# A change to a kernel

A Trainium2 kernel in Tile. Each change is traced through the code before it is run; then its result is given, and at the end why.

## The inputs

From the reference program:

~~~python
D_MODEL = 2048
BATCH = 1
SEQ = 512
DEPTH = 1
MEM_LEN = 256
ROPE_THETA = 500000.0
EPS = 1e-6
Q_BLOCK = 128
NEG = -1e30
NSA_HEADS = 16
NSA_KV_HEADS = 4
NSA_HPG = NSA_HEADS // NSA_KV_HEADS
NSA_DK = 96
NSA_DV = 64
NSA_ROT = NSA_DK // 4
CMP_BLOCK = 32
CMP_STRIDE = 16
SEL_BLOCK = 64
SEL_TOPK = 16
WINDOW = 512
MLA_HEADS = 16
MLA_NOPE = 64
MLA_ROPE = 32
MLA_DV = 64
MLA_Q_RANK = 512
MLA_KV_RANK = 256
XA_HEADS = 4
XA_DIM = 128
D_FF = 4 * D_MODEL
SPLITS = (NSA_HEADS * NSA_DK,
          NSA_KV_HEADS * NSA_DK, NSA_KV_HEADS * NSA_DV,
          NSA_KV_HEADS * NSA_DK, NSA_KV_HEADS * NSA_DV,
          NSA_KV_HEADS * NSA_DK, NSA_KV_HEADS * NSA_DV,
          NSA_HEADS * 3,
          MLA_Q_RANK, MLA_KV_RANK, MLA_ROPE,
          D_MODEL, D_MODEL)
D_IN = (NSA_HEADS * NSA_DK + 3 * NSA_KV_HEADS * (NSA_DK + NSA_DV) + NSA_HEADS * 3
        + MLA_Q_RANK + MLA_KV_RANK + MLA_ROPE + 2 * D_MODEL)
kernel_name = 'hybrid_nsa_mla_gated_block'
~~~

The reference program's inputs, by name, type and shape:

~~~text
x: float32 [1, 512, 2048]
mem: float32 [1, 256, 2048]
g_mix: float32 [1, 2048]
w_in: float32 [1, 2048, 8400]
cmp_pos_k: float32 [1, 32, 96]
cmp_w1_k: float32 [1, 3072, 96]
cmp_w2_k: float32 [1, 96, 96]
cmp_pos_v: float32 [1, 32, 64]
cmp_w1_v: float32 [1, 2048, 64]
cmp_w2_v: float32 [1, 64, 64]
mla_g_q: float32 [1, 512]
mla_w_uq: float32 [1, 512, 1536]
mla_g_kv: float32 [1, 256]
mla_w_uk: float32 [1, 256, 1024]
mla_w_uv: float32 [1, 256, 1024]
w_o_nsa: float32 [1, 1024, 2048]
w_o_mla: float32 [1, 1024, 2048]
w_out: float32 [1, 2048, 2048]
g_xattn: float32 [1, 2048]
g_mem: float32 [1, 2048]
xa_wq: float32 [1, 2048, 512]
xa_wkv: float32 [1, 2048, 1024]
xa_wo: float32 [1, 512, 2048]
g_mlp: float32 [1, 2048]
w_ff1: float32 [1, 2048, 8192]
w_ff2: float32 [1, 8192, 2048]
g_final: float32 [2048]
~~~

## The kernel

This version passes the check below. Parts that the changes do not touch are left out, as marked.

~~~python
from collections import deque
from contextlib import ExitStack
import numpy as np
import concourse.bass as bass
import concourse.tile as tile
from concourse import mybir
F32 = mybir.dt.float32
F32R = mybir.dt.float32r
AF = mybir.ActivationFunctionType
OP = mybir.AluOpType
S, D, DFF, MEM = 512, 2048, 8192, 256
KT = D // 128
EPS = 1e-6
# ... lines 14 to 37 left out
def _rope(dim):
    inv = (1.0 / (np.float32(THETA) ** (np.arange(0, dim, 2, dtype=np.float32) / np.float32(dim)))).astype(np.float32)
    ang = np.arange(S, dtype=np.float32)[:, None] * inv[None, :]
    c, s = np.cos(ang), np.sin(ang)
    cc = np.concatenate([c, c], 1).reshape(4, 128, dim).transpose(1, 0, 2)
    ss = np.concatenate([-s, s], 1).reshape(4, 128, dim).transpose(1, 0, 2)
    return cc.reshape(128, -1), ss.reshape(128, -1)
# ... lines 45 to 67 left out
def _units(a):
    u = {}
    w = a["w_in"][0].reshape(KT, 128, -1)
    def cols(lst):
# ... lines 72 to 75 left out
    for c, parts in enumerate(CHUNKS):
        ch["P", c] = cols([(O_PART[nm] + i * n, n) for nm, i in parts for n in [part_cols(nm)]])
    ch["M", 0] = cols([(O_CQ, NC_M[0])])
    ch["M", 1] = cols([(O_CQ + NC_M[0], NC_M[1])])
# ... lines 80 to 86 left out
    feat("ga", w[:, :, O_GA:O_GA + D], KT)
    feat("gb", w[:, :, O_GB:O_GB + D], KT)
# ... lines 89 to 96 left out
    feat("wn", a["w_o_nsa"][0].reshape(8, 128, D), KT)
    feat("wm", a["w_o_mla"][0].reshape(8, 128, D), KT)
    wo = a["w_out"][0].reshape(KT, 128, 2, D // 2)
# ... lines 100 to 107 left out
    xo = a["xa_wo"][0].reshape(4, 128, D)
# ... lines 109 to 122 left out
    f2 = a["w_ff2"][0].reshape(DFF // 128, 128, 2, D // 2)
# ... lines 124 to 146 left out
class Slots:
    def __init__(self, pool, name, n, cols):
        self.pool, self.name, self.cols = pool, name, cols
        self.free, self.of, self.low = deque(range(n)), {}, n
        self.lent, self.out = deque(), {}
    def get(self):
        i = self.free.popleft()
        t = self.pool.tile([128, self.cols], F32, name=f"{self.name}{i}")
        self.of[id(t)] = (i, t)
        self.low = min(self.low, len(self.free))
        return t
# ... lines 158 to 163 left out
    def put(self, t):
        if id(t) in self.out:
            self.lent.append(self.out.pop(id(t)))
        else:
            self.free.append(self.of.pop(id(t))[0])
# ... lines 169 to 173 left out
class Stream:
    RAW, HLB = 2, 3
    def __init__(self, k, dram, order, info):
        self.k, self.dram, self.order, self.info = k, dram, order, info
        self.raw = [k.slots.get() for _ in range(self.RAW)]
        self.hl = [(k.slots.get(), k.slots.get()) for _ in range(self.HLB)]
        self.n = self.nd = self.ns = self.warm = 0
        self.log = []
        self.last = len([t for t in order if t[0] not in ("f1", "f2", "w2")]) if order else 0
# ... lines 183 to 193 left out
    def _split(self, upto):
        self.warm += 2
        upto = min(upto, self.warm)
        while self.ns < upto and self.ns < 2 * self.last:
            n, half = divmod(self.ns, 2)
# ... lines 199 to 206 left out
    def mid(self):
        if self.order is not None:
            self._split(2 * (self.n + self.HLB - 1))
    def prime(self, upto):
        if self.order is not None:
            self._dma(upto)
    def end(self):
        for t in [*self.raw, *(t for h in self.hl for t in h)]:
            self.k.slots.put(t)
    def get(self, tag):
        n = self.n
        self.n += 1
        if self.order is None:
            self.log.append(tag)
            return HL(*self.hl[0])
        assert self.order[n] == tag, (self.order[n], tag)
        self._split(2 * (n + self.HLB) - 1)
        c = self.info[tag][1]
        h, l = self.hl[n % self.HLB]
        return HL(h[:, :c], l[:, :c])
def merge(a, b, lead):
    t = sorted([((i + 0.5) / len(a), 0, f) for i, f in enumerate(a)]
               + [(lead + (1 - lead) * (i + 0.5) / len(b), 1, f) for i, f in enumerate(b)], key=lambda x: x[:2])
    return [f for _, _, f in t]
def drain(g):
    for _ in g:
        pass
class Side:
# ... lines 235 to 239 left out
    def add(self, g):
        self.q.append(g)
    def step(self):
        while self.q:
            if next(self.q[0], self) is not self:
# ... lines 245 to 247 left out
    def step_post(self):
        if self.post is not None and next(self.post, self) is self:
            self.post = None
    def end_post(self):
        while self.post is not None:
            self.starved = False
            self.step_post()
            if self.starved and not self.step():
                raise RuntimeError("no area is free")
    def run(self, n, post):
        if post and self.post is not None:
# ... lines 259 to 272 left out
class Layer:
    def __init__(self, tc, ctx, a, order, info):
# ... lines 275 to 278 left out
        self.sm = pool("small", 5)
# ... lines 280 to 292 left out
        self.slots = Slots(sp, "s", N_SLOTS, 1024)
# ... lines 294 to 298 left out
        self.smls = self.slots.get()
        self.sml = self.smls[:, 768:768 + M_N]
        self.rbc = cp.tile([128, 512], F32, name="rbc")
        c = self.cst
        self.ident, self.ones = c[:, C_ID:C_ID + 128], c[:, C_ONE:C_ONE + 1]
        self.PP = cp.tile([128, 2560], F32, name="PP")
        self.P = [self.PP[:, 1280 * i:1280 * i + 1280] for i in range(2)]
        self.pi = self.pti = 0
        self.prev = None
        self.side = Side()
    def mm(self, ps, a, b, first, last):
        t = self.nc.tensor
        t.matmul(ps, a.hr, b.hr, start=first, stop=False)
        t.matmul(ps, a.hr, b.lr, start=False, stop=False)
        t.matmul(ps, a.lr, b.hr, start=False, stop=last)
    def split(self, o, src, scale=None):
        nc = self.nc
        if scale is None:
            nc.scalar.copy(o.hr, src)
            nc.vector.tensor_sub(o.lr, src, o.hi)
        else:
            nc.scalar.activation(o.hr, src, AF.Copy, scale=scale)
            nc.vector.scalar_tensor_tensor(o.lr, src, scale, o.hi, op0=OP.mult, op1=OP.subtract)
    def new_mm(self):
        return self.psmm.tile([128, 512], F32, name="mm")
    def new_st(self):
        return self.psst.tile([128, 512], F32, name="st")
    def new_o(self):
        return self.pso.tile([128, 512], F32, name="o")
    def slot_hl(self, rows=128, n=512):
        t = self.slots.get()
        h = HL(t[:rows, :n], t[:rows, 512:512 + n])
        h.slot = t
        return h
    def put(self, *hs):
        for h in hs:
            t = h.slot if isinstance(h, HL) else h
            (self.pairs if id(t) in self.pairs.of else self.slots).put(t)
# ... lines 337 to 348 stand in the diff
        nc.vector.scalar_tensor_tensor(out, t, 1.5, r, op0=OP.add, op1=OP.mult)
        return out
    def col_stats(self, acc, name, nt=4):
        ps = self.new_st()
        for t in range(nt):
            self.nc.tensor.matmul(ps[:, t:t + 1], acc[:, t * 128:t * 128 + 128], self.ones,
                                  start=True, stop=True)
        return self.rsqrt(ps[:, :nt], nt, D, name)
    def bcast(self, r, out, nt=4):
        ps = self.new_st()
        for t in range(nt):
            self.nc.tensor.matmul(ps[:, t * 128:t * 128 + 128], r[:, t:t + 1].to_broadcast([128, 128]), self.ident,
                                  start=True, stop=True)
        self.nc.scalar.copy(out, ps[:, :nt * 128])
    def sumsq(self, src, k, sq, acc):
        nc = self.nc
        if k == 0:
            nc.scalar.activation(acc, src, AF.Square)
        else:
            nc.scalar.activation(sq, src, AF.Square)
            nc.gpsimd.tensor_add(acc, acc, sq)
    def rope(self, v, n, off, dim, cb, sb, tt):
        nc = self.nc
        h = dim // 2
        c = self.cst[:, cb + tt * dim:cb + (tt + 1) * dim][:, None, :].to_broadcast([128, n, dim])
        s = self.cst[:, sb + tt * dim:sb + (tt + 1) * dim]
        t1, t2 = (self.tp.tile([128, 128], F32, name=f"rp{i}")[:, :n * dim].rearrange("p (n d) -> p n d", n=n)
                  for i in range(2))
        x = v[:, :, off:off + dim]
        nc.gpsimd.tensor_mul(t1, x, c)
        nc.gpsimd.tensor_mul(t2[:, :, :h], x[:, :, h:], s[:, None, :h].to_broadcast([128, n, h]))
        nc.gpsimd.tensor_mul(t2[:, :, h:], x[:, :, :h], s[:, None, h:].to_broadcast([128, n, h]))
        nc.gpsimd.tensor_add(x, t1, t2)
    def Rv(self, tt, n):
        return self.R[tt // 2][:, (tt % 2) * 512:(tt % 2) * 512 + n]
    def heads_T(self, n, take):
        for v in range(n):
            while not self.slots.free:
# ... lines 387 to 396 left out
    def chunk(self, name, c, ncols, evac, rate, nk=16, per=2, xs=None, on_k=None, by_term=False):
        xs = xs or self.X
        ps = [self.new_mm()[:, :ncols] for _ in range(4)]
# ... lines 400 to 439 left out
    def soft(self, ps, p, mask, sc, mx, sm):
        nc = self.nc
        nc.vector.tensor_tensor_reduce(p, ps, mask, -sc, 3e38, OP.add, OP.min, mx)
        nc.scalar.activation(p, p, AF.Exp, bias=mx, scale=-1.0, accum_out=sm)
    def scores(self, item):
# ... lines 445 to 448 left out
        mx, sm, r = (self.sm.tile([128, 4], F32, name=n) for n in ("mx", "sm", "r"))
        q, k, gate, cgate = item["q"], item["k"], item.get("gate"), item.get("cgate")
        if cgate:
            item["Pc"] = self.pc.tile([128, 4, 32], F32, name="pc")
            cmx, csm, cr = (self.sm.tile([128, 4], F32, name=n) for n in ("cmx", "csm", "cr"))
        mem = item.get("mem")
        def norm(p, ri, g):
            nc.vector.tensor_scalar(p, p, ri, g, op0=OP.mult, op1=OP.mult if g is not None else OP.bypass)
        def at(i):
            return (256 * i, 256) if mem else (64 * i * (i + 1), (i + 1) * 128)
        def step(i):
            if i >= 0:
                o, n = at(i)
# ... lines 462 to 467 left out
                elif i < 3:
# ... lines 469 to 475 left out
                self.soft(ps, P[:, o:o + n], mask, SC_XA if mem else SC_ATT, mx[:, i:i + 1], sm[:, i:i + 1])
# ... lines 477 to 479 left out
            if i < 3:
                j = i + 1
                o, n = at(j)
                nc.vector.reciprocal(r[:, j:j + 1], sm[:, j:j + 1])
                if cgate and i < 0:
                    nc.vector.reciprocal(cr, csm)
# ... lines 486 to 492 left out
    def values(self, item):
# ... lines 494 to 513 left out
        def pv(kt):
            first, last = item["first"] and kt == nkt - 1, item["last"] and kt == 0
            if first:
# ... lines 517 to 520 left out
            if mem:
                self.mm(o, v, h, first, last)
            else:
                nc.tensor.matmul(o, v, h.hr, start=first, stop=False, skip_group_check=True)
# ... lines 525 to 565 left out
    def start(self):
        nc, a = self.nc, self.a
        first = self.sm.tile([128, 4], F32, name="mx")
        zero = self.sm.tile([128, 4], F32, name="sm")
        nc.gpsimd.memset(zero, 0.0)
        nc.gpsimd.memset(first, 0.0)
        nc.scalar.activation(first, first, AF.Copy, scale=first[:, 0:1])
        ps = self.new_st()
        for _ in range(ZEROS):
            nc.tensor.matmul(ps[:, :128], zero[:, 0:1].to_broadcast([128, 128]), zero[:, 0:1].to_broadcast([128, 128]),
                             start=True, stop=True)
        self.X = [self.slot_hl() for _ in range(KT)]
        self.xraw, self.xslots = self.halves(8)
        self.R = [self.slots.get() for _ in range(2)]
        self.xg = self.R[0]
# ... lines 581 to 602 left out
    def xsplit(self, k):
        g = self.gains[:, G_MIX + k:G_MIX + k + 1] if k else self.xg[:, 512 + G_MIX:512 + G_MIX + 1]
        self.split(self.X[k], self.xof(k), g)
# ... lines 606 to 613 left out
    def proj(self):
        nc = self.nc
        kh, kl, self.vc2 = (self.pairs.get() for _ in range(3))
# ... lines 617 to 640 left out
        for c, parts in enumerate(CHUNKS):
            n = sum(part_cols(nm) for nm, _ in parts)
            def evac(tt, ps, n=n, raw=c == 0):
                if raw:
                    nc.scalar.copy(self.Rv(tt, n), ps)
                else:
                    nc.scalar.activation(self.Rv(tt, n), ps, AF.Copy, scale=self.rx[:, tt:tt + 1])
# ... lines 648 to 654 left out
    def proj_post(self, c):
        nc = self.nc
        at, o = {}, 0
        for nm, i in CHUNKS[c]:
            at.setdefault(nm, []).append((i, o))
            o += part_cols(nm)
        nh = sum(len(at.get(nm, ())) for nm in ("q", "kc", "ks", "kw"))
        g = at["vs"][0][0] if "vs" in at else None
        if g is not None:
# ... lines 664 to 668 left out
        for tt in range(4):
            r = self.Rv(tt, 512)
            if c == 0:
                nc.vector.tensor_scalar(r, r, self.rx[:, tt:tt + 1], None, op0=OP.mult)
            self.rope(r[:, :96 * nh].rearrange("p (n d) -> p n d", n=nh), nh, 0, ROT_A, C_CA, C_SA, tt)
            if "g" in at:
                x, o = self.G[:, tt, :], at["g"][0][1]
                nc.scalar.activation(x, r[:, o:o + 48], AF.Tanh, scale=0.5)
                nc.vector.tensor_scalar(x, x, 0.5, 0.5, op0=OP.mult, op1=OP.add)
            if g is not None:
                for w, nm in enumerate(("vs", "vw")):
                    o, e = w * 512 + tt * 128, at[nm][0][1]
# ... lines 681 to 683 left out
        if "vc" in at:
            for tt in range(4):
                self.to_compress(at, tt)
# ... lines 687 to 690 left out
        for nm, x in (("q", None), ("ks", 1), ("kw", 2)):
            for i, o in at.get(nm, ()):
# ... lines 693 to 705 left out
        if c == 1:
            self.side.add(cmp)
        if c in READY:
            h0, h1 = READY[c]
            g = h0 // 4
            def start():
                if g == 0:
                    self.pt = [self.slot_hl() for _ in range(LAG + 1)]
# ... lines 714 to 716 left out
            self.side.add(self.attend(self.nsa_items(g, range(h0, h1)), start if h0 % 4 == 0 else None))
    def to_compress(self, at, tt):
# ... lines 719 to 723 left out
        if "kc" in at:
            ps = self.new_st()
            for i, o in at["kc"]:
# ... lines 727 to 731 left out
        g0 = at["vc"][0][0]
        for i, o in at["vc"]:
# ... lines 734 to 740 left out
    def compress(self):
# ... lines 742 to 745 left out
        for i in range(2):
            at = lambda x: self.phases(x)[:, :, 130 * i:130 * i + 1]
# ... lines 748 to 750 left out
            nc.scalar.copy(at(k.hr), pk)
            nc.vector.tensor_sub(at(k.lr), pk, at(k.hi))
            nc.scalar.copy(at(vh.bitcast(F32R)), pv)
            nc.vector.tensor_sub(at(vl.bitcast(F32R)), pv, at(vh))
# ... lines 755 to 786 left out
        for _ in range(3):
            yield
        for nm, d, w2c in (("k", 96, M_W2K), ("v", 64, M_W2V)):
            acc = self.new_o()
            for _ in range(4):
                p0, w, used = ready.popleft()
                for n, _ in enumerate(self.cmp_taps(nm, p0, w, acc)):
# ... lines 794 to 802 left out
            bias = hs[:d, 640:641]
            nc.vector.tensor_add(bias, y[:, 0:1], y[:, 126:127])
            f3 = lambda x: x.rearrange("p (g c) -> p g c", g=4)
            x, t, hh = (f3(hs[:d, 128 * i:128 * i + 128])[:, :, :31] for i in range(3))
            nc.vector.tensor_scalar(x, y[:, 2:126].rearrange("p (c g) -> p g c", g=4), bias, None, op0=OP.add)
            nc.scalar.activation(t, x, AF.Square)
            nc.vector.tensor_scalar(t, t, 0.044715, 1.0, op0=OP.mult, op1=OP.add)
            nc.vector.tensor_mul(t, t, x)
            nc.scalar.activation(t, t, AF.Tanh, scale=float(np.sqrt(2.0 / np.pi)))
            nc.vector.scalar_tensor_tensor(hh, t, 1.0, x, op0=OP.add, op1=OP.mult)
            nc.vector.tensor_scalar(hh, hh, 0.5, None, op0=OP.mult)
            hh = hs[:d, 256:384]
            for _ in range(5):
# ... lines 816 to 831 left out
    def cmp_taps(self, nm, p0, w, acc):
        t = self.nc.tensor
        def mm(o, a, b, first=False):
            t.matmul(o, a, b, start=first, stop=False, skip_group_check=True)
        for i in range(8):
            late, q = divmod(p0 + i, 16)
            run = slice(132 * q + 6 * late, 132 * q + 6 * late + 126)
            o = slice(2 * late, 2 * late + 126)
            first = p0 + i == 0
            if nm == "k":
                wp, b = w[:96, 96 * i:96 * i + 96], self.kc[:96, run]
                mm(acc[:96, o], wp.hr, b.hr, first)
# ... lines 844 to 846 left out
            else:
                mm(acc[:, o], w[:, i, :], self.vc2.bitcast(F32R)[:, run], first)
                if i % 2:
                    yield
    def nsa_items(self, g, heads):
        kp, ks, kw, vs = self.grp[g]
        vr, vcr = vs.bitcast(F32R), self.vcc.bitcast(F32R)
        its = []
        for h in heads:
            gate = [lambda i, c=3 * h + b: self.G[:, i, c:c + 1] for b in range(3)]
            q, last = self.q[h], h % 4 == 3
            its.append({"q": q, "k": ks, "gate": gate[1], "cgate": self.G[:, :, 3 * h], "first": True, "last": False,
                        "v": lambda kt: vcr[:, g, :] if kt == 4 else vr[:, kt * 128:kt * 128 + 128]})
            its.append({"q": q, "k": kw, "gate": gate[2], "first": False, "last": True,
# ... lines 861 to 866 left out
    def proj_m(self, rate):
# ... lines 868 to 871 left out
        def evac(c):
            def f(tt, ps):
                nc.scalar.activation(self.Rv(tt, NC_M[c]), ps, AF.Copy, scale=self.rx[:, tt:tt + 1])
            return f
        def post(c):
            for tt in range(4):
                r = self.Rv(tt, 512)
                sq = self.gst
                n = 384 if c == 0 else 128
                nc.scalar.activation(sq[:, :n], r[:, :n], AF.Square, accum_out=self.ssq[:, 4 * c + tt:4 * c + tt + 1])
                if c:
                    nc.scalar.activation(sq[:, 128:384], r[:, 128:384], AF.Square, accum_out=self.ssk[:, tt:tt + 1])
# ... lines 884 to 899 left out
            if c:
                nc.vector.tensor_add(self.ssq[:, :4], self.ssq[:, :4], self.ssq[:, 4:])
                self.rq = self.rsqrt(self.ssq[:, :4], 4, 512, "rq")
                self.rkv = self.rsqrt(self.ssk, 4, 256, "rkv")
# ... lines 904 to 906 left out
    def gate(self, i, rate):
        nc = self.nc
        ps = self.ft("ga" if i < KT else "gb", i % KT, self.X, rate)
        nc.vector.tensor_mul(self.gst, ps, self.rbc)
        nc.scalar.activation(self.gst, self.gst, AF.Tanh, scale=0.5)
        nc.scalar.dma_start(self.d_g[i], self.gst)
    def mla_q(self, q, rate):
        nc = self.nc
        out = []
        def evac(tt, ps):
            nc.scalar.activation(self.Rv(tt, 384), ps, AF.Copy, scale=self.rq[:, tt:tt + 1])
# ... lines 918 to 925 left out
    def mla_kv(self, q, rate):
# ... lines 927 to 930 left out
        def evac(tt, ps):
# ... lines 932 to 934 left out
            nc.scalar.activation(r[:, :, :64], p[:, 0], AF.Copy, scale=sc)
            nc.gpsimd.tensor_copy(r[:, :, 64:], self.Rv(tt, 512)[:, None, 416:448].to_broadcast([128, 4, 32]))
            hi, lo = vv[:, :, tt, :64], vv[:, :, tt, 64:]
            nc.scalar.activation(hi.bitcast(F32R), p[:, 1], AF.Copy, scale=sc)
            nc.vector.scalar_tensor_tensor(lo.bitcast(F32R), p[:, 1], sc, hi, op0=OP.mult, op1=OP.subtract)
# ... lines 940 to 942 left out
    def mla_items(self, q, qs, ks, vs):
        its = []
        vr = vs.bitcast(F32R)
        for j in range(4):
            its.append({"q": qs[j], "k": ks[j], "first": True, "last": True,
# ... lines 948 to 952 left out
    def mla(self, rate):
        gates = deque(range(2 * KT))
        def fill(n, r=rate):
            for _ in range(min(n, len(gates))):
# ... lines 957 to 964 left out
        for q in range(4):
            self.side.add(self.attend(self.mla_items(q, qs, ks, vs)))
# ... lines 967 to 974 left out
        self.put(*self.cpairs, *self.R)
        self.N = []
        self.n_load = self.load_o(self.d_nsa, self.N)
        while gates:
            fill(1, T["rl"])
            for _ in range(2):
# ... lines 981 to 983 left out
        self.put(*self.X)
# ... lines 985 to 994 left out
    def mix(self):
# ... lines 996 to 998 left out
        self.rp = [self.pairs.get() for _ in range(4)]
# ... lines 1000 to 1006 left out
        self.side.add(self.flush())
        for d in range(KT):
            ps = self.ft("wn", d, N, 2.0)
            nc.vector.scalar_tensor_tensor(self.RES[d], st[d % 4], 1.0, ps, op0=OP.add, op1=OP.mult)
# ... lines 1011 to 1016 left out
            if d >= 3:
                for _ in range(2):
# ... lines 1019 to 1026 left out
        for d in range(KT):
            ps = self.ft("wm", d, M)
            g = st[d % 4]
            nc.vector.scalar_tensor_tensor(g, g, 1.0, ps, op0=OP.add, op1=OP.mult)
# ... lines 1031 to 1042 left out
    def mem_load(self):
        nc = self.nc
        self.MX = []
        self.mslots = [self.slots.get() for _ in range(8)]
# ... lines 1047 to 1063 left out
    def mem_kv(self):
# ... lines 1065 to 1074 left out
        last = None
# ... lines 1076 to 1081 left out
        ps = [self.new_mm() for _ in range(2)]
# ... lines 1083 to 1090 left out
        for i in range(2):
            nc.scalar.activation(self.vf[:, i * 512:i * 512 + 512], ps[i], AF.Copy, scale=self.rm[:, i:i + 1])
        self.put(t, self.macc_slot, *self.mslots)
    def to_features(self, d, ps):
        for t in range(4):
            self.nc.tensor.transpose(ps[:, t * 128:t * 128 + 128],
                                     self.R[t, d // 8][:, d % 8 * 128:d % 8 * 128 + 128], self.ident)
        return ps
    def xq_in(self, d, ps):
        i = {8: 0, 10: 1, 0: 2, 2: 3, 4: 4}.get(d - d % 2)
        if i is None:
# ... lines 1102 to 1111 left out
    def cross(self, rate, out):
        nc = self.nc
        self.pt = [self.slot_hl() for _ in range(LAG + 1)]
        tmp, sl = self.halves(2)
        self.oX = [self.slot_hl() for _ in range(4)]
        ks, vs = ((self.slots.get(), self.slots.get()) for _ in range(2))
        K, V = HL(*ks), HL(*vs)
        ps = [self.new_mm() for _ in range(4)]
        for m in range(24):
# ... lines 1121 to 1127 left out
            if h == 2:
# ... lines 1129 to 1132 left out
                if k == 14:
                    self.rx2 = out.rstd(range(4), "rx2")
                    out.finish()
                    warm = self.sm.tile([128, 4], F32, name="mx")
                    nc.scalar.activation(warm, self.rx2, AF.Exp, scale=-1.0)
# ... lines 1138 to 1140 left out
        for n, (h, at) in enumerate(((0, 1), (1, 1), (2, 1), (3, 0), (3, 1))):
            w = self.W.get(("xq", at, h if at else 3))
            for i in range(8):
                k = i if at else 8 + i
                self.mm(ps[h], w[:, 128 * i:128 * i + 128], self.HG[k], at == 0 and i == 0, at == 1 and i == 7)
                self.side.run(rate, False)
                if i == 3:
                    self.W.mid()
                    if wait:
                        self.side.add(wait.popleft())
                if n == 0 and i == 4:
                    self.bcast(self.rx2, self.rbc)
            if at == 0:
# ... lines 1154 to 1158 left out
            wait.append(self.attend([{
                "mem": True, "q": q, "k": K[:, h * 256:h * 256 + 256], "first": True, "last": True,
                "v": lambda kt, h=h: V[:, kt * 512 + h * 128:kt * 512 + h * 128 + 128],
                "fin": lambda O, h=h: self.split(self.oX[h], O), "done": lambda q=q: self.put(q)}]))
        self.put(*[h for h in self.HG if h.slot is not None], self.kf, self.vf)
        self.put(*self.rp)
        for _ in range(N_PAIRS):
# ... lines 1166 to 1168 left out
        for f in range(4):
            ps = [self.new_mm() for _ in range(4)]
            for h in range(2):
                w = self.W.get(("xo", f, h))
                for kk in range(2):
                    k = 2 * h + kk
                    if f == 0 and k == 3:
                        self.side.drain()
                        self.put(*self.pt, *ks, *vs, *sl)
                        self.slots.lend(self.PP[:, :1024], self.PP[:, 1024:2048])
                    for t in range(4):
                        self.mm(ps[t], self.oX[k][:, 128 * t:128 * t + 128], w[:, 512 * kk:512 * kk + 512],
                                k == 0, k == 3)
                        if f == 0 and k == 0 and t == 2:
                            self.side.add(wait.popleft())
                            self.side.add(self.flush())
                        if f == 0 and k < 3:
                            self.side.run(2.0, False)
                        if f and 0 < k < 3 and t % 2:
                            mlp.x_in(4 * f + 2 * k - 6 + t // 2, self.new_st())
                        if k == 3:
                            r = mlp.row(t, f)
                            nc.vector.tensor_add(r, ps[t], r)
                    if f and k == 0:
                        for t in range(4 if f < 3 else 2):
                            mlp.square(t, f - 1)
                    if f == 2 and k > 1 or f == 3 and k < 2:
                        mlp.res_out((k - 2) % 4)
                    if f == 1 and k == 3:
                        mlp.loads(4)
                    if f == 2 and k == 3 or f == 3 and k < 3:
                        mlp.ahead((k + 1) % 4)
                    if kk == 0:
                        self.W.mid()
        self.put(*self.oX)
        self.W.end()
        return mlp
class Mlp:
    USE = ((0, (0, 0), 1), (1, (1, 1), 1), (0, (0, 1), -1), (1, (0, 1), 1), (0, (1, 1), -1), (1, (0, 0), 1),
           (0, (1, 0), 1))
    FIRST = (True, True, False, False, False, True, False)
    SIDE = ((0, 0), None, None, None, None, (0, 1), (1, 1))
# ... lines 1211 to 1216 stand in the diff
        self.S, self.sums, self.m = {}, {}, None
        self.nl = self.nh = self.no = 0
        self.units = 4 * (self.NP + 7 * self.CH)
    def __init__(self, k):
        self.begin(k)
        self.jobs, self.turned = deque(), deque()
        self.R = k.R
        self.us, self.usl = k.halves(4)
        self.sq = k.rbc
        self.nu = 0
        self.cols = k.PP[:, 2048:]
        self.A = {(t, h): [k.slots.plain() for _ in range(2)] for t in range(2) for h in range(2)}
    def x(self, d, t):
        return self.A[t, d // 8][d // 4 % 2][:, d % 4 * 256:d % 4 * 256 + 256]
# ... lines 1231 to 1237 stand in the diff
        if n in (0, 3, 5):
            t = self.k.slots.plain()
            self.nc.sync.dma_start(t, src)
            if n == 0:
                self.chain[j] = t
            elif n == 3:
                self.third[j] = t
        else:
            t = (self.third if n == 4 else self.chain)[j]
            self.nc.gpsimd.dma_start(t, src, accum_op=OP.add)
        self.raw[i] = t
    def high(self, i):
        t = HL(self.k.slots.get(), self.k.slots.get())
        self.nc.scalar.copy(t.hr, self.raw[i])
        self.hl[i] = t
# ... lines 1253 to 1263 stand in the diff
        self.loads(min(i + 2, n))
        while self.nh < min(i + 2, n):
            self.high(self.nh)
            self.nh += 1
        while self.no < min(i + 1, n):
            self.low(self.no)
            self.no += 1
        self.loads(min(i + 2 + LOADS, n))
    def block(self, c, a):
        if c < self.CH:
            t = self.k.slots.plain()
# ... lines 1275 to 1285 stand in the diff
        if n == 1:
            v.tensor_sub(o, A[1, 0][h], A[1, 1][h])
        elif n == 2:
            v.tensor_sub(o, self.m[h], A[0, 0][h])
        elif n == 3:
            v.tensor_add(o, self.m[h], A[0, 1][h])
# ... lines 1292 to 1298 stand in the diff
            if p < 7:
                if h == 0:
                    self.sums[n] = [self.k.slots.plain() for _ in range(2)]
                self.add(n, h, self.sums[n][h])
                if h:
                    self.m = self.sums[n]
            t = self.sums[n][h]
        else:
            if n == 1:
                self.m = [self.k.slots.plain()]
            t = self.m[0]
            self.add(n, 0, t)
        x = HL(self.k.slots.get(), self.k.slots.get())
        self.nc.scalar.copy(x.hr, t)
        self.S[p, h] = (x, t)
# ... lines 1314 to 1324 stand in the diff
                put(self.A[1, 0][h])
            if p >= self.NP - 7:
                put(t)
    def ahead(self, step):
        if step < 2:
            self.stat(0, step)
            self.prep(step - 1)
        else:
            self.stat_low(0, step - 2)
            self.prep(step - 1)
    def run(self, out):
        k = self.k
        if self.W.order is None:
# ... lines 1338 to 1348 stand in the diff
            if n == 0:
                X = [k.new_mm() if p else k.new_st() for _ in range(nb)]
            if n in (1, 5):
                Y = [k.new_st() if p > 6 else k.new_mm() for _ in range(min(nb, 3))] + [k.new_o() for _ in range(nb - 3)]
            ps = (X, Y)[which]
            nh = 1 if p + 1 >= self.NP else 2
            for j in range(4):
                i = 4 * p + j
                self.copies()
                self.prep(i + AHEAD)
                if j == 0:
                    self.blocks(p + 1)
                if j == 1 and p in (self.NP - 9, self.NP - 7, self.NP - 5, self.NP - 3):
                    self.res_in((p - self.NP + 9) // 2)
                if j % 2 == 0 and j // 2 < nh:
                    self.stat(p + 1, j // 2)
                if j % 2 and j // 2 < nh:
# ... lines 1366 to 1373 stand in the diff
                        self.x_in(12 + 2 * j + d, k.new_mm())
                if p == 0 and j == 3:
                    self.square(2, 2)
                    self.square(3, 2)
                if p == 1:
                    self.square(j, 3)
                if p == 2 and j == 2:
# ... lines 1381 to 1395 stand in the diff
            if p < self.NP:
                S = self.S[p, j // 2][0]
                for i in range(2):
                    o = (2 * j + i) % 4 * 256 + 128 * t
                    self.mm(ps[t], S[:, o:o + 128], B[:, 512 * i:512 * i + 512], first and i == 0, last and i == 1)
            else:
                S, o = self.S[p, 0][0], 256 * j + 128 * t
                for i in range(2):
                    self.mm(ps[2 * t + i], S[:, o:o + 128], B[:, 512 * i:512 * i + 512], first, last)
        if 1 in ts:
            self.k.put(B.hi, B.lo)
            if j == 3 or j == 1 and p < self.NP:
                self.k.put(S.hi, S.lo)
    def mm(self, ps, a, b, first, last):
        m = self.nc.tensor.matmul
        m(ps, a.hr, b.hr, start=first, stop=False, skip_group_check=True)
        m(ps, a.hr, b.lr, start=False, stop=False, skip_group_check=True)
        m(ps, a.lr, b.hr, start=False, stop=last, skip_group_check=True)
    def use1(self, p, ps):
        nc, C = self.nc, self.C
        c, n = divmod(p, 7)
        _, blk, sign = self.USE[n]
        if n in (0, 1, 2, 6):
            C[blk] = self.k.slots.plain()
        for t in range(2):
            o = C[blk][:, 512 * t:512 * t + 512]
            if n < 3:
                nc.scalar.copy(o, ps[t])
                continue
            if n == 3:
                nc.vector.tensor_sub(o, ps[t], o)
            elif n == 4:
                nc.vector.tensor_sub(o, o, ps[t])
            elif n == 5:
                nc.vector.tensor_add(o, ps[t], o)
            r = self.r[:, 2 * blk[0] + t:2 * blk[0] + t + 1]
            nc.vector.tensor_scalar(o, ps[t] if n == 6 else o, 0.0, r, op0=OP.max, op1=OP.mult)
            nc.scalar.activation(o, o, AF.Square)
        if n in (4, 6):
            b = blk[1] if n == 4 else 0
            cs = [C.pop((t, b)) for t in range(2)]
# ... lines 1437 to 1443 stand in the diff
                if sign > 0:
                    self.nc.vector.tensor_add(r, ps[2 * t + j], r)
                else:
                    self.nc.vector.tensor_sub(r, r, ps[2 * t + j])
    def half(self):
        self.nu += 1
        return self.us[self.nu % 4]
    def x_in(self, d, ps):
        k, nc = self.k, self.nc
        ps, g = k.to_features(d, ps), k.gains[:, G_MLP + d:G_MLP + d + 1]
        nc.scalar.activation(self.x(d, 0), ps[:, :256], AF.Copy, scale=g)
        nc.vector.tensor_scalar(self.x(d, 1), ps[:, 256:], g, None, op0=OP.mult)
    def res_out(self, t):
        self.nc.sync.dma_start(self.k.d_r[t], self.R[t, 0])
        self.k.put(self.R.pop((t, 0)))
    def u_T(self, c, b, j, cs, last):
        k, nc = self.k, self.nc
        ps = k.new_st() if last and j < 3 else k.new_o()
        for t in range(4):
            o = t % 2 * 512 + j * 128
            nc.tensor.transpose(ps[:, t * 128:t * 128 + 128], cs[t // 2][:, o:o + 128], k.ident)
        if j == 3:
            k.put(*cs)
        self.turned.append((ps, k.d_u[c, b, :, :, j, :].rearrange("t p n -> p t n")))
    def copies(self):
        while self.turned:
            ps, d = self.turned.popleft()
            u = self.half()
            self.nc.scalar.copy(u, ps)
            self.nc.scalar.dma_start(d, u.rearrange("p (t n) -> p t n", t=2))
    def res_in(self, t):
        self.R[t, 0] = self.k.slots.plain()
# ... lines 1476 to 1519 stand in the diff
    def gain_rows(self):
        k, nc = self.k, self.nc
# ... lines 1522 to 1551 stand in the diff
    def __init__(self, k):
        self.begin(k)
        self.R = k.R = {}
        k.rp.append(k.pairs.get())
        k.slots.lend(k.PP[:, :1024], k.PP[:, 1024:2048], k.rp[4][:, :1024], k.rp[4][:, 1024:2048])
        self.own = k.slots.get()
        self.sq, self.cols = self.own[:, :512], self.own[:, 512:]
        self.rows = deque((t, b) for a, b in ((0, 0), (1, 1), (0, 1), (1, 0)) for t in (2 * a, 2 * a + 1))
    def finish(self):
        self.k.put(self.own)
    def tiles(self, t):
        return t.rearrange("p (k n) -> p k n", k=4)
    def blocks(self, p):
        if p < 7 * self.CH:
            c = p // 7
            self.A = {(t, h): [self.tiles(self.k.rp[2 * c + h][:, :2048])[:, :, 256 * t:256 * t + 256]]
                      for t in range(2) for h in range(2)}
    def stat(self, p, h):
        n = p % 7
        if self.SIDE[n]:
            t = self.A[self.SIDE[n]][0]
        else:
            if n == 1:
                self.mt = self.k.slots.plain()
                self.m = [self.tiles(self.mt)]
            t = self.m[0]
            self.add(n, 0, t)
        x = HL(self.k.slots.get(), self.k.slots.get())
        self.nc.scalar.activation(self.tiles(x.hr), t, AF.Copy, scale=0.5)
        self.S[p, h] = (x, t)
    def stat_low(self, p, h):
        x, t = self.S[p, h]
        self.nc.vector.scalar_tensor_tensor(self.tiles(x.lr), t, 0.5, self.tiles(x.hi), op0=OP.mult, op1=OP.subtract)
        if p % 7 == 4:
            self.k.put(self.mt)
    def ahead(self, step):
        if step == 2:
            self.blocks(0)
            self.stat(0, 0)
        if step == 3:
            self.stat_low(0, 0)
        self.prep(step - 1)
    def row_in(self):
        t, b = self.rows.popleft()
        self.R[t, b] = self.k.slots.get()
        self.nc.sync.dma_start(self.R[t, b], self.k.a["xr"][128 * t:128 * t + 128, 1024 * b:1024 * b + 1024])
    def run(self):
        k = self.k
        last = 7 * self.CH - 1
        k.HG = [None] * KT
        X = Y = None
        for p in range(last + 1):
            n = p % 7
            if n == 0:
                X = [k.new_st() for _ in range(3)] + [k.new_o()]
            if n in (1, 5):
                Y = [k.new_mm() for _ in range(4)]
            ps = (X, Y)[self.USE[n][0]]
            for j in range(4):
                self.prep(4 * p + j + AHEAD)
# ... lines 1612 to 1627 left out
            if last - 4 < p:
                a, b = self.USE[n][1]
                for t in range(2):
                    for q in range(2):
                        self.square(2 * a + t, 2 * b + q)
# ... lines 1633 to 1644 left out
def _host(inputs):
# ... lines 1646 to 1666 left out
    arrays = {
# ... lines 1668 to 1671 left out
        "wts": wts, "gf": np.ascontiguousarray(a["g_final"].reshape(1, D)), "cst": _consts(), "sml": sml,
# ... lines 1673 to 1676 left out
def kernel(**inputs):
# ... lines 1678 to 1683 left out
    aps["out"] = nc.dram_tensor("out_0_dram", (S, D), F32, kind="ExternalOutput").ap()
# ... lines 1685 to 1687 left out
    return r.results[0]["out_0_dram"].reshape(1, S, D)
~~~

## The check

Each version is built for the chip and then run in the instruction-level simulator with its race detector on. The run must end, and the outputs must be finite and agree with the reference within bounds. A version can fail by a data race, a semaphore race, a deadlock, NaN or inf, wrong values, a read of memory that it has not written, or a refusal by the build. The simulator fills memory that was never written with NaN and refuses most reads of bytes that still belong to an earlier tile. Tile gives a tile its slot at its first write; tiles of one tag take their slots in the order in which the code first writes them, while other ready work may be reordered; a deadlock over slots is found when the kernel is built. The race detector takes semaphore waits and drains, with what follows from them, as order. Queue order serves between TensorE's matmuls and transposes, except in the row-tile case below; on another engine it does not order a compute instruction's write after an earlier compute instruction's read, whatever the distance. It also counts as data races, when nothing orders them, two engines on one PSUM bank and 32-partition quadrant, reads included; two matmuls from different row tiles of one tiling mode into one bank and quadrant; and two Pool instructions in which different Q7 cores both read or both write the same 16 partitions, the cores being counted from each operand's start partition. A wait on an engine's compute instruction covers its earlier compute instructions. Most reads of SBUF or PSUM bytes last written under another tensor's name are refused, padding included.

## Change 1, to the kernel above

~~~diff
--- before.py
+++ after.py
@@ -337,12 +337,14 @@
     def halves(self, n):
         sl = [self.slots.get() for _ in range((n + 1) // 2)]
         return [sl[i // 2][:, (i % 2) * 512:(i % 2) * 512 + 512] for i in range(n)], sl
-    def rsqrt(self, ss, n, dim, name):
+    def rsqrt(self, ss, n, dim, name, meanwhile=None):
         nc = self.nc
         v, r, t = (self.sm.tile([128, 8], F32, name=f"rs{i}")[:, :n] for i in range(3))
         out = self.cp.tile([128, n], F32, name=name)
         nc.vector.tensor_scalar(v, ss, 1.0 / dim, EPS, op0=OP.mult, op1=OP.add)
         nc.scalar.activation(r, v, AF.Sqrt)
+        if meanwhile:
+            meanwhile()
         nc.vector.reciprocal(r, r)
         nc.vector.tensor_mul(t, r, r)
         nc.vector.scalar_tensor_tensor(t, t, -0.5, v, op0=OP.mult, op1=OP.mult)
@@ -1211,6 +1213,13 @@
     CH = 8
     NP = 7 * CH
     TAG = "f2"
+    LAST = (5, 0, 1, 2, 3, 4, 6)
+    DONE = {0: (0, 0), 4: (1, 1)}
+    def at(self, p):
+        c, n = divmod(p - self.NP if p >= self.NP else p, 7)
+        return c, self.LAST[n] if self.in_last(p) else n
+    def in_last(self, p):
+        return p >= 2 * self.NP - 7
     def begin(self, k):
         self.k, self.nc, self.W = k, k.nc, k.W
         self.raw, self.hl, self.chain, self.third = {}, {}, {}, {}
@@ -1231,7 +1240,7 @@
     def load(self, i):
         p, j = divmod(i, 4)
         layer = p >= self.NP
-        c, n = divmod(p - self.NP if layer else p, 7)
+        c, n = self.at(p)
         h, b = ((0, 0), (0, 1), (1, 1), (1, 1), (0, 1), (1, 0), (1, 0))[n]
         tag = (self.TAG, 8 * c + 4 * h + j, b) if layer else ("f1", c, h, b, j)
         src = self.W.src(tag) if self.W.order is not None else None
@@ -1253,11 +1262,14 @@
     def low(self, i):
         t, r = self.hl[i], self.raw.pop(i)
         self.nc.vector.tensor_sub(t.lr, r, t.hi)
-        if i // 4 % 7 >= 4:
+        if self.in_last(i // 4) and self.at(i // 4)[1] == 2:
+            self.load(i + 12)
+        if self.at(i // 4)[1] >= 4:
             self.k.put(r)
     def loads(self, upto):
         while self.nl < upto:
-            self.load(self.nl)
+            if not self.in_last(self.nl // 4) or self.at(self.nl // 4)[1] != 6:
+                self.load(self.nl)
             self.nl += 1
     def prep(self, i):
         n = self.units
@@ -1275,11 +1287,17 @@
             self.A[a] = [t]
             self.nc.sync.dma_start(t, self.k.d_u[c, a[1], a[0]].rearrange("p k n -> p (k n)"))
     def blocks(self, p):
-        c, n = divmod(p - self.NP, 7)
-        if n == 6 and c >= -1:
-            self.block(c + 1, (0, 0))
-        elif c >= 0:
-            for a in {0: [(1, 0), (1, 1)], 1: [(0, 1)]}.get(n, []):
+        if p < self.NP - 1:
+            return
+        c, n = self.at(p)
+        if p == self.NP - 1:
+            c = -1
+        if n == 6:
+            self.block(c + 1, (0, 1) if self.in_last(p + 1) else (0, 0))
+        elif n == 5 and self.in_last(p):
+            self.block(c, (0, 0))
+        else:
+            for a in {0: [(1, 0), (1, 1)], 1: [] if self.in_last(p) else [(0, 1)]}.get(n, []):
                 self.block(c, a)
     def add(self, n, h, o):
         v, A = self.nc.vector, self.A
@@ -1292,7 +1310,7 @@
         elif n == 4:
             v.tensor_sub(o, A[0, 0][h], A[1, 0][h])
     def stat(self, p, h):
-        n, first = p % 7, p < self.NP
+        n, first = self.at(p)[1], p < self.NP
         if self.SIDE[n]:
             t = self.A[self.SIDE[n]][h]
         elif first:
@@ -1314,11 +1332,13 @@
     def stat_low(self, p, h):
         x, t = self.S[p, h]
         self.nc.vector.tensor_sub(x.lr, t, x.hi)
-        n, put = p % 7, self.k.put
+        n, put = self.at(p)[1], self.k.put
         if p >= self.NP:
             if n == 4:
                 put(*self.m, *self.A[0, 0], *self.A[1, 0])
-            elif n >= 5:
+                if self.in_last(p):
+                    put(*self.A[0, 1])
+            elif n == 6 or n == 5 and not self.in_last(p):
                 put(t)
         else:
             if p == 4:
@@ -1338,11 +1358,11 @@
             self.W.log += [("f1", c, h, b, i) for c in range(8) for h in range(2) for b in range(2) for i in range(4)]
             self.W.log += [("f2", t, h) for t in range(DFF // 128) for h in range(2)]
             self.W.log += [("w2", t, h) for t in range(KT) for h in range(2)]
-        self.C = {}
+        self.C, self.out = {}, out
         X = Y = None
         last = 2 * self.NP - 1
         for p in range(last):
-            n, layer = p % 7, p // self.NP
+            n, layer = self.at(p)[1], p // self.NP
             nb = 4 if layer else 2
             which = self.USE[n][0]
             self.copies()
@@ -1366,8 +1386,12 @@
                     self.stat_low(p + 1, j // 2)
                 while self.jobs and (self.jobs[0][0] <= i or i == 4 * self.NP + 3):
                     self.jobs.popleft()[1]()
-                if p in (last - 2, last - 1):
-                    self.gain(2 * (p - last + 2) + j // 2, 2 + j % 2)
+                if self.in_last(p):
+                    if n in (1, 2) and j == 1:
+                        self.gain(n - 1, 0)
+                    if n == 4 and j in (1, 2):
+                        for q in range(2):
+                            self.square(j - 1, 2 + q)
                 self.part(p, j, ps, range(2))
                 if p == 0 and j < 2:
                     for d in (0, 1):
@@ -1381,15 +1405,17 @@
                     self.r = self.rstd(range(4), "rx3")
                 if p == last - 14 and j == 0:
                     self.gain_rows()
+            if p == last - 1:
+                self.prep(4 * last + 3)
             (self.use2 if layer else self.use1)(p, ps)
-            if last - 4 < p:
-                a, b = self.USE[n][1]
+            if self.in_last(p) and n in (0, 4):
+                a, b = self.DONE[n]
                 for t in range(2):
                     for q in range(2):
                         self.square(2 * a + t, 2 * b + q)
-        self.end(last, X, out)
+        self.end(last, X)
     def part(self, p, j, ps, ts):
-        n = p % 7
+        n = self.at(p)[1]
         B = self.hl[4 * p + j]
         first, last = self.FIRST[n] and j == 0, j == 3
         for t in ts:
@@ -1437,7 +1463,7 @@
             for j in range(4):
                 self.jobs.append((4 * p + 6 + (j // 2 if p == self.NP - 1 else 2 * j), lambda j=j: self.u_T(c, b, j, cs, p == self.NP - 1)))
     def use2(self, p, ps, ts=range(2)):
-        _, (a, b), sign = self.USE[p % 7]
+        _, (a, b), sign = self.USE[self.at(p)[1]]
         for t in ts:
             for j in range(2):
                 r = self.row(2 * a + t, 2 * b + j)
@@ -1476,44 +1502,61 @@
         self.nc.sync.dma_start(self.R[t, 0], self.k.d_r[t])
     def row(self, t, q):
         return self.R[t, q // 2][:, q % 2 * 512:q % 2 * 512 + 512]
-    def end(self, p, X, out):
+    def end(self, p, X):
         k, nc = self.k, self.nc
-        self.out = out
-        self.prep(4 * p + 3)
         r = self.rstd([0, 1])
         for t in range(2):
-            self.scaled(t, r[:, t:t + 1])
-        for t in range(2):
-            for q in range(2):
-                self.both(t, q, r[:, t:t + 1])
-            self.write(t, 0)
+            self.scaled(t, 0, r[:, t:t + 1])
+        self.both(0, 1, r[:, :1])
+        self.gain(2, 1)
         for j in range(4):
             self.part(p, j, X, [0])
         self.use2(p, X, [0])
         self.square(2, 0)
         self.square(2, 1)
+        self.gain(3, 1)
         for j in range(4):
             self.part3(p, j, 0, X[2])
-        nc.vector.tensor_add(self.row(3, 0), X[2], self.row(3, 0))
-        r = self.rstd([2])
+        x = self.row(3, 0)
+        r2 = self.rstd([2], "rx41", meanwhile=lambda: nc.vector.tensor_add(x, X[2], x))
+        self.scaled(2, 1, r2)
         self.square(3, 0)
-        self.scaled(2, r)
-        self.both(2, 0, r)
+        self.both(2, 0, r2)
         for j in range(4):
             self.part3(p, j, 1, X[3])
-        nc.vector.tensor_add(self.row(3, 1), X[3], self.row(3, 1))
-        self.square(3, 1)
-        self.both(2, 1, r)
-        self.write(2, 0)
-        r = self.rstd([3])
-        for n in range(2):
-            for q in (n + 2, n):
-                x = self.row(3, q)
-                if q > 1:
-                    nc.scalar.activation(x, x, AF.Copy, scale=r)
-                else:
-                    self.both(3, q, r)
-                (nc.scalar if q == 3 else nc.sync).dma_start(out[384:, 512 * q:512 * q + 512], x)
+        x = self.row(3, 1)
+        nc.vector.tensor_add(x, X[3], x)
+        self.square(3, 1, 16)
+        v = self.partial(12)
+        s = self.root(v, 16)
+        self.both(1, 1, r[:, 1:])
+        r = self.rooted(s, v, 16)
+        for q in (0, 2, 1, 3):
+            x = self.row(3, q)
+            if q > 1:
+                nc.scalar.activation(x, x, AF.Copy, scale=r)
+            else:
+                nc.vector.scalar_tensor_tensor(x, x, r, self.g[0][:, 512 * q:512 * q + 512], op0=OP.mult, op1=OP.mult)
+            (nc.scalar if q == 3 else nc.sync).dma_start(self.out[384:, 512 * q:512 * q + 512], x)
+    def partial(self, c):
+        v = self.k.sm.tile([128, 8], F32, name="rs0")[:, :1]
+        o = self.cols
+        self.nc.vector.tensor_add(v, o[:, c:c + 1], o[:, c + 2:c + 3])
+        self.nc.vector.tensor_add(v, v, o[:, c + 3:c + 4])
+        self.nc.vector.tensor_scalar(v, v, 0.25 / D, 0.25 * EPS, op0=OP.mult, op1=OP.add)
+        return v
+    def root(self, v, c):
+        s = self.k.sm.tile([128, 8], F32, name="rs1")[:, :1]
+        self.nc.scalar.activation(s, self.cols[:, c:c + 1], AF.Sqrt, bias=v, scale=0.25 / D)
+        return s
+    def rooted(self, s, v, c):
+        k, v_ = self.k, self.nc.vector
+        w, r = k.sm.tile([128, 8], F32, name="rs2")[:, :1], k.sm.tile([128, 4], F32, name="r")[:, :1]
+        v_.tensor_scalar(w, self.cols[:, c:c + 1], 0.25 / D, v, op0=OP.mult, op1=OP.add)
+        v_.reciprocal(r, s)
+        v_.scalar_tensor_tensor(w, w, r, s, op0=OP.mult, op1=OP.add)
+        v_.reciprocal(r, w)
+        return r
     def part3(self, p, j, i, ps):
         S, B, o = self.S[p, 0][0], self.hl[4 * p + j], 256 * j + 128
         self.mm(ps, S[:, o:o + 128], B[:, 512 * i:512 * i + 512], False, j == 3)
@@ -1522,30 +1565,33 @@
         self.g = [k.slots.plain() for _ in range(2)]
         for b in range(2):
             nc.sync.dma_start(self.g[b], k.a["gf"][:, 1024 * b:1024 * b + 1024].to_broadcast([128, 1024]))
-    def square(self, t, q):
-        self.nc.scalar.activation(self.sq, self.row(t, q), AF.Square,
-                                  accum_out=self.cols[:, 4 * t + q:4 * t + q + 1])
-    def rstd(self, ts, name=None):
+    def square(self, t, q, o=None):
+        o = 4 * t + q if o is None else o
+        self.nc.scalar.activation(self.sq, self.row(t, q), AF.Square, accum_out=self.cols[:, o:o + 1])
+    def rstd(self, ts, name=None, meanwhile=None):
         k, nc = self.k, self.nc
         n = len(ts)
-        s = self.cols[:, 16 + ts[0]:16 + ts[0] + n]
+        s = self.cols[:, 20 + ts[0]:20 + ts[0] + n]
         nc.vector.tensor_reduce(s, self.cols[:, 4 * ts[0]:4 * ts[0] + 4 * n].rearrange("p (t q) -> p t q", q=4),
                                 axis=mybir.AxisListType.X, op=OP.add)
-        return k.rsqrt(s, n, D, name or f"rx4{ts[0] % 2}")
-    def gain(self, t, q):
-        x = self.row(t, q)
-        self.nc.vector.tensor_mul(x, x, self.g[q // 2][:, q % 2 * 512:q % 2 * 512 + 512])
-    def scaled(self, t, r):
-        x = self.R[t, 1]
+        return k.rsqrt(s, n, D, name or f"rx4{ts[0] % 2}", meanwhile)
+    def gain(self, t, b):
+        x = self.R[t, b]
+        self.nc.vector.tensor_mul(x, x, self.g[b])
+    def scaled(self, t, b, r):
+        x = self.R[t, b]
         self.nc.scalar.activation(x, x, AF.Copy, scale=r)
-        self.write(t, 1)
-    def both(self, t, q, r):
-        x, g = self.row(t, q), self.g[0][:, 512 * q:512 * q + 512]
-        self.nc.vector.scalar_tensor_tensor(x, x, r, g, op0=OP.mult, op1=OP.mult)
+        self.write(t, b)
+    def both(self, t, b, r):
+        x = self.R[t, b]
+        self.nc.vector.scalar_tensor_tensor(x, x, r, self.g[b], op0=OP.mult, op1=OP.mult)
+        self.write(t, b)
     def write(self, t, b):
         self.nc.sync.dma_start(self.out[128 * t:128 * t + 128, 1024 * b:1024 * b + 1024], self.R[t, b])
 class Out(Mlp):
     CH = 2
+    def in_last(self, p):
+        return False
     NP = 0
     TAG = "w2"
     COPIED = ((), (), (8, 9, 10), (11, 12, 13))
~~~

### Trace

1. Hunks in order.
- `rsqrt` gains a callback, run after the Sqrt.
- `LAST`, `DONE`, `at` and `in_last` permute products for p ≥ 105 (CH=8, NP=56): 5,0,1,2,3,4,6.
- `load`, `low` and `loads`: raw slots, and an early n=6 load.
- `blocks`, `stat` and `stat_low`: A slots.
- `run`, `part` and `use2`: product index, squares and gains.
- `end` is rewritten with `partial`, `root` and `rooted` (`sm` tags rs0, rs1, rs2, r).
- `square`, `rstd` and `cols` offsets, plus the `gain`/`scaled`/`both` signatures.
- `Out.in_last` returns False.

2. The index. `at(104)`=(7-1,6), `at(105)`=(7,5), `at(106)`=(7,0), `at(111)`=(7,6). For 56 ≤ p < 105 the result equals the old `p % 7`, since 56 is a multiple of 7. For `Out`, NP is 0 and `in_last` is False, so `at` is plain `divmod(p, 7)`.

3. Does the permuted order keep the accumulations? X takes 0,2,4,6 and Y takes 1,3, with 5 alone. In the new order X still sees 0,2,4,6, created by `n == 0` at p=106. Y is created at p=105 for 5 and anew at p=107 for 1, then 3 adds to it. `FIRST` is True for 0, 1 and 5 only. The Y of p=105 has been consumed by `use2` before p=107 asks for another. Sums are unchanged.

4. Which outputs are finished when? (0,0) takes 5 and 0, so it is complete after n=0; (1,1) takes 1 and 4, complete after n=4; (0,1) takes 2 and 3. `DONE = {0: (0, 0), 4: (1, 1)}` matches. The squares of rows 0 and 1, quarters 2 and 3, come at n=4 with j=1,2, after `use2` of n=3. The gains on `R[0,0]` and `R[1,0]` come at n=1 and n=2, after their squares. No square sees a row that already holds its gain.

5. Raw loads. At p=105 n=5 takes a fresh slot, and `low` puts it, 5 being ≥ 4. n=0 starts `chain`; n=1 and n=2 accumulate on it; n=3 starts `third`; n=4 adds to it. n=2 sits at p=108 and n=6 at p=111, three products or 12 units apart, with the same j. `load(i + 12)` follows `tensor_sub(t.lr, r, t.hi)` in program order, so the accumulate comes after the readers that Tile tracks. `loads` then skips n=6 but still advances `nl`, so it is loaded once. `raw[i+12]` is set long before `high(i+12)`. The chain slot is put only at n=6.

6. Could the accumulating DMA race with `high` or `low` of n=2? Those instructions read the same tile under the same name, and Tile emits the waits. Two accumulates on one chain need the first to have landed, as the Trainium skill's DMA page demands a semaphore wait; the intervening reads of the tile are ordered after the first and before the second. Closed.

7. A blocks. `blocks(104)`, run in p=103, loads (0,1) of chunk 7; the old (0,1) was put by `stat_low(103)` in p=102. `blocks(105)` in p=104 loads (0,0); `blocks(106)` in p=105 loads (1,0) and (1,1). `stat(105)` in p=104 reads (0,1); `stat(106)` in p=105 reads (0,0); `stat(107)` in p=106 reads (1,0) and (1,1). n=3 reads (0,1) again, and it is still held: n=5 in the last chunk does not put it. n=4 puts m, (0,0), (1,0) and (0,1); n=6 puts (1,1). Every block is put exactly once, after its last read. `blocks(111)` asks for chunk 8, refused by `if c < self.CH`.

8. `blocks(55)`: n=6, c set to −1, so `block(0, (0, 0))`, since `in_last(56)` is false. As before.

9. Slot pressure: is there a new peak? Old: four A blocks plus m until `stat_low` of n=4, beside chain and third raws, followed by n=5 raws. New: the same five until n=4, but n=6 follows and takes no new raw slot. At the chunk boundary the n=5 raws replace the released chain, as the n=0 raws did. `N_SLOTS` is not printed, but the count does not grow.

10. `prep(4 * last + 3)` moved ahead of `use2` of p=110: prep(447) reaches unit 448 of 448. `part(110, 3)` has already put its operands, so the slots match the old place.

11. `cols` is 512 wide. Squares use 0–15, `square(3, 1, 16)` uses 16, and `rstd` writes from 20. `rstd([0,1])` reads 0–7 and writes 20–21; `rstd([2])` reads 8–11 and writes 22. `partial(12)` adds 12, 14 and 15 and omits 13, whose old value belongs to an earlier norm; column 16 stands for it. No overlap and none unwritten.

12. Is `r` overwritten while `both(1, 1, r[:, 1:])` still needs it? The first is named "rx40"; the second is explicitly "rx41". Under the default naming both would be "rx40". Here they are distinct, so no slot wait forms.

13. The root. v = 0.25·(three squares)/D + 0.25·EPS. `root` gives s ≈ √m/2. In `rooted`, w = m/4, r = 1/s, w = w·r + s ≈ √m, r = 1/√m. That is a Newton step, correct in scale. The bias `v` is a [128,1] fp32 pointer with an immediate scale, as `soft` already uses with `bias=mx`. `tensor_scalar` takes one immediate and one [128,1] scalar; the Trainium skill allows both scalar kinds. Tags rs0–rs2 keep shape [128,8] and "r" keeps [128,4], each written before its read.

14. `end` rows. `scaled(0,0)`, `scaled(1,0)`: gained earlier. `both(0,1)` and `both(1,1)`: not gained before. `gain(2,1)` then `scaled(2,1)`; `both(2,0)` ungained. Row 3: `gain(3,1)`, then Copy with scale for q=2,3; quarters 0 and 1 take scale and gain together. Every row is scaled once, gained once and written once. Squares of `R[2,1]` and `R[3,1]` come at n=4, before their gains.

15. `meanwhile` adds X[2] to row (3,0) on VectorE, after the four `part3` matmuls and before `square(3, 0)`. X[3] is added after its own. VectorE alone reads X[2], one PSUM input, while TensorE goes on to X[3], another `mm` tile. The lambda's `x` is called before it is rebound.

16. Weighing. No fault was found on the printed lines. The riskiest new access is the early `load(i + 12)` on the chain, closed by its place after `low`'s subtraction and by the skip in `loads`; next is the longer hold of A[0,1], closed by `put(*self.A[0, 1])` at n=4. Hidden parts (`W.src`, `N_SLOTS`) leave small doubt. The version should pass.

Verdict before the run: it passes the check (chance of passing: 88 in 100).

### Result

The version passed the check. It also gave the right result on a Trainium2 chip.

## Why change 1 passed

A near version deadlocked:

~~~text
DeadlockException: Deadlock detected!
Tile rx40_23098 (needed by I-23105, InstTensorScalarPtr from kernel.py::351) is waiting for a slot of tag 'rx40' (without tag= or offset=, a tile's tag is its name) of pool 'consts' (bufs=1); all of that tag's slots are held by rx40_23039.
If the tiles on a line above must be live at the same time, raise bufs= for their tag or give some of them another tag.
  line 1731, in kernel: with tile.TileContext(nc) as tc, ExitStack() as ctx:
~~~

From that version to this one:

~~~diff
--- before.py
+++ after.py
@@ -1519,5 +1519,5 @@
             self.part3(p, j, 0, X[2])
         x = self.row(3, 0)
-        r2 = self.rstd([2], meanwhile=lambda: nc.vector.tensor_add(x, X[2], x))
+        r2 = self.rstd([2], "rx41", meanwhile=lambda: nc.vector.tensor_add(x, X[2], x))
         self.scaled(2, 1, r2)
         self.square(3, 0)
~~~

The easiest place to break is the reciprocal root of rows 0 and 1. `r = self.rstd([0, 1])` takes the default name `f"rx4{ts[0] % 2}"`, which is `rx40`. The change moves the last reader of that tile, `self.both(1, 1, r[:, 1:])`, below the whole norm of row 2.

`rstd([2])` would by default also be `rx40`, because 2 % 2 is 0. In the near version it is. The message says the new `rx40` tile waits for the one slot (bufs=1) in pool `consts`, which the earlier `rx40` holds. The holder is likely the tile from `rstd([0, 1])`, kept by `both(1, 1, ...)`, which the code issues after the second tile's first write. The message names no reader.

In the kernel before, `both` for rows 0 and 1 finished with `r` before `rstd([2])`, so reuse of `rx40` was harmless.

Here `r2 = self.rstd([2], "rx41", ...)` gives row 2 its own tag. `rx41` is free because the old `rstd([3])`, which had that name, is replaced by `root` and `rooted`, which use the `sm` tags.

The message gives the tag, its one slot and the tile that holds it. That a tile keeps its slot until every access to it is done is how Tile releases tiles, and the message does not state it.

The trace in hindsight. The forecast was right. Step 12 decided it: it compared the names and saw that the default for `[2]` would again be "rx40".

Step 15 is false in "the four `part3` matmuls": four calls of `part3` each run `self.mm`, which issues three, so 12 `part3` matmuls stand before the add. Its order holds.

Step 16 ranks `load(i + 12)` as the riskiest access, while the near version failed at the tile name closed in step 12.

Step 9 could not form a total because `N_SLOTS` is left out; the passing build settles that doubt, and the passed check the one about `W.src`. Step 12 did not have the pool's bufs=1, which only the message prints. Recounted and holding: products 105 to 111, 448 units, columns 0 to 16 and 20 to 22, and the factor in `rooted`.

To carry over. When a reader of a named single-slot tile is moved later, list every later tile whose computed name comes out the same, and check that none is first written before that reader.
